# A change to a kernel

A Trainium2 kernel in Tile. Each change is traced through the code before it is run; then its result is given, and at the end why.

## The inputs

From the reference program:

~~~python
D_MODEL = 1024
BATCH = 1
SEQ = 512
DEPTH = 2
GRID_W = 64
CTX_LEN = 256
HEAD_DIM = 64
N_HEADS_A = 8
N_KV_A = 2
N_HEADS_B = 8
N_KV_B = 2
BRANCH_WIDTH = 512
CONV_K = 3
WINDOW = 128
Q_BLOCK = 128
N_BRANCH = 3
N_EXPERTS = 16
EXPERT_HIDDEN = 1024
CAPACITY_FACTOR = 2
ROPE_BASE = 10000.0
EPS = 1e-6
NEG_INF = -1e30
KV_A = N_KV_A * HEAD_DIM
KV_B = N_KV_B * HEAD_DIM
KV_END = 2 * KV_A + 2 * KV_B
OFF_QA = KV_END
OFF_QB = OFF_QA + N_HEADS_A * HEAD_DIM
OFF_CONV = OFF_QB + N_HEADS_B * HEAD_DIM
OFF_GATE = OFF_CONV + 3 * BRANCH_WIDTH
PROJ_WIDTH = OFF_GATE + N_BRANCH * D_MODEL
DEPTH_2 = 1
A_HEAD_DIM = 64
A_HEADS_PER_GROUP = 4
A_GROUPS = ((128, 1), (512, 4), (2048, 16))
A_HEADS = A_HEADS_PER_GROUP * len(A_GROUPS)
A_WIDTH = A_HEADS * A_HEAD_DIM
A_OUT = A_HEADS_PER_GROUP * A_HEAD_DIM
A_ROT_DIM = A_HEAD_DIM // 4
A_ROPE_THETA = 500000.0
B_HEADS = 8
B_NOPE = 64
B_ROPE = 32
B_QK = B_NOPE + B_ROPE
B_V = 64
B_Q_RANK = 512
B_KV_RANK = 256
B_ROPE_THETA = 10000.0
def setup_inputs(seed=0):
    out = dict(first_inputs(seed))
    for name, value in second_inputs(seed + 1).items():
        if name != "x":
            out[name + "_2"] = value
    return out
def setup_inputs(seed=0):
    import zlib
    import numpy as np
    out = dict(_drawn_inputs(seed))
    spreads = {}
    factors = {'g_mix': 3.532,
     'g_ffn': 4.627,
     'qg_a': 8.0,
     'kg_a': 8.0,
     'qg_b': 8.0,
     'kg_b': 8.0,
     'sink_b': 8.0,
     'b_gate_2': 64.0,
     'mla_q_norm_2': 22.68,
     'norm_mix_pre_2': 6.072,
     'mla_kv_norm_2': 8.0,
     'w_o_a_2': 3.127,
     'norm_mix_post_2': 8.0,
     'norm_mlp_pre_2': 8.0,
     'norm_mlp_post_2': 21.702}
    for name, (base, spread) in spreads.items():
        noise = np.random.default_rng([zlib.crc32(name.encode()), seed]).standard_normal(out[name].shape)
        drawn = base * np.exp(spread * noise) if base else spread * noise
        out[name] = __import__('jax').numpy.asarray(drawn.astype(out[name].dtype))
    for name, factor in factors.items():
        out[name] = (out[name] * factor).astype(out[name].dtype)
    return out
~~~

## The kernel

This version passes the check below. Parts that the changes do not touch are left out, as marked.

~~~python
import itertools
from contextlib import ExitStack
import numpy as np
import concourse.bass as bass
import concourse.tile as tile
from concourse import mybir
F32 = mybir.dt.float32
F32R = mybir.dt.float32r
BF16 = mybir.dt.bfloat16
U32 = mybir.dt.uint32
AF = mybir.ActivationFunctionType
ALU = mybir.AluOpType
AX = mybir.AxisListType.X
PSUM = bass.MemoryType.PSUM
DRAM = bass.MemoryType.DRAM
D = 1024
KD = 8
TL = 512
TC = 256
NE = 16
EPS = 1e-6
MASKED = -(2.0 ** 100)
def shape_constants():
# ... lines 24 to 41 left out
    row, col = (n // 64).astype(f), (n % 64).astype(f)
# ... lines 43 to 53 left out
    lat = (r // 64) == (e % 2)
# ... lines 55 to 60 left out
class Kernel:
# ... lines 62 to 67 left out
    def mm3(self, ps, wh, wl, xh, xl, first, last, skip=False):
        mm = self.nc.tensor.matmul
        mm(ps, wh, xh, start=first, stop=False, skip_group_check=skip)
        mm(ps, wh, xl, start=False, stop=False, skip_group_check=skip)
        mm(ps, wl, xh, start=False, stop=last, skip_group_check=skip)
# ... lines 73 to 118 left out
        ps = [self.pd.tile([128, 512], F32, name="d", tag="d") for _ in range(min(n, self.nd))]
        return ps + [self.po.tile([128, 512], F32, name="o", tag="o") for _ in range(n - len(ps))]
    def tm(self, W, nk, c0, ncol, xh, xl, T, consume, arriving=False, pairs=False):
        nt = T // 128
        per = 1024 // ncol
        chunks = [(ch, min(per, nk - ch)) for ch in range(0, nk, per)]
        def product(t, ps, ch, ck, h, l, only=None):
# ... lines 126 to 210 left out
    def spread(self, r, T, tag="oj"):
        nc = self.nc
        ps = self.pt.tile([128, 512], F32, name="rps", tag="t")
        for t in range(T // 128):
            dg = self.sp.tile([128, 128], F32, name="diag", tag="diag", bufs=2)
# ... lines 216 to 222 left out
    def norm(self, x, nk, T, n):
        nc = self.nc
        acc = None
# ... lines 226 to 232 left out
        nt = T // 128
        ps = self.pt.tile([128, 512], F32, name="nps", tag="t")
# ... lines 235 to 242 left out
    def norm_split(self, x, nk, T, A, B, h, l, r=None, rows=None):
# ... lines 244 to 267 left out
        acc = None
# ... lines 269 to 275 left out
        ps = self.pt.tile([128, 512], F32, name="nps", tag="t")
# ... lines 277 to 280 left out
        ps = self.pt.tile([128, 512], F32, name="nps", tag="t")
        self.fold(ps, acc, slice(0, 4))
        self.rstd(r, ps[:, :4], D)
    def fold(self, ps, acc, columns=slice(0, 8)):
# ... lines 285 to 291 left out
        ps = self.pd.tile([128, 512], F32, name="cps", tag="d")
# ... lines 293 to 296 left out
    def constants(self):
        nc, A, cp = self.nc, self.A, self.cp
        self.ident = cp.tile([128, 128], F32, name="ident")
# ... lines 300 to 306 left out
        self.ones = cp.tile([128, 128], F32, name="ones")
# ... lines 308 to 429 left out
    def mcol(self, l, i, p):
        return self.mod[l][:, i, p * 8:p * 8 + 8]
    def load_transposed(self, src, T, dst, tok):
        nc = self.nc
        nt = T // 128
# ... lines 435 to 438 left out
        for t in range(nt):
            xt = tok[:, t]
            for hf in range(2):
# ... lines 442 to 446 left out
                pv = ps.rearrange("p (j f) -> p j f", j=4)
# ... lines 448 to 477 left out
        nc, tp = self.nc, self.tp
        shape = lambda a: a[:, :H * 128].rearrange("p (t h d) -> p t h d", t=2, d=64)
        sq, n = (shape(tp.tile([128, 512], F32, name=nm, tag="hn", bufs=4)) for nm in ("hsq", "hn"))
# ... lines 481 to 497 left out
    def kv_consume(self, gain, kT, V):
        nc = self.nc
        def consume(t, ps):
            raw = self.tp.tile([128, 512], F32, name="kvraw", tag="hn", bufs=4)
            nc.scalar.activation(raw, ps, AF.Copy)
            rv = raw.rearrange("p (t h d) -> p t h d", t=2, d=64)
            n = self.head_norm(rv[:, :, 0:2], 2, gain, t)
            khl = self.tp.tile([128, 4, 2, 2, 64], F32R, name="khl", tag="big", bufs=2)
            nb = n[:, :, None, :].to_broadcast([128, 4, 2, 64])
            nc.scalar.activation(khl[:, :, 0], nb, AF.Copy)
            nc.vector.tensor_sub(khl[:, :, 1], nb, khl[:, :, 0])
            for g in range(2):
                v = V[g][:, t:t + 2].rearrange("p t (a d) -> p t a d", d=64)
                nc.scalar.activation(v[:, :, g], rv[:, :, 2 + g], AF.Copy)
                nc.vector.tensor_sub(v[:, :, 1 - g], rv[:, :, 2 + g], v[:, :, g])
# ... lines 513 to 525 left out
    def q_consume(self, gain, qT):
        nc = self.nc
        def consume(t, ps):
            raw = self.tp.tile([128, 512], F32, name="qraw", tag="hn", bufs=4)
            nc.scalar.activation(raw, ps, AF.Copy)
            n = self.head_norm(raw.rearrange("p (t h d) -> p t h d", t=2, d=64), 4, gain, t)
            qhl = self.tp.tile([128, 8, 2, 64], F32R, name="qhl", tag="big", bufs=2)
# ... lines 533 to 544 left out
    def softmax_head(self, S, s0, s1, sink):
        nc = self.nc
        st = self.sp.tile([128, 4], F32, name="st", tag="st")
        nm, ls, es = st[:, 0:1], st[:, 1:2], st[:, 2:3]
        nc.vector.tensor_reduce(nm, S[:, s0:s1], axis=AX, op=ALU.max, negate=True)
# ... lines 550 to 557 left out
        nc.vector.tensor_scalar(p, p, ls, None, ALU.mult)
        return p
    def pv(self, probs, c, o, v, first, last):
        nc = self.nc
        pt = self.pt.tile([128, 512], F32, name="ppt", tag="t")
        for h in range(4):
            nc.tensor.transpose(pt[:, h * 128:h * 128 + 128], probs[h], self.ident)
# ... lines 565 to 568 left out
        def products():
            nc.tensor.matmul(o, v, ph, start=first, stop=False)
            nc.tensor.matmul(o, v, pl, start=False, stop=last)
        return products
    def join(self, o, g, oh, ol, os_):
        nc = self.nc
        m, c = slice(64 * g, 64 * g + 64), slice(64 - 64 * g, 128 - 64 * g)
# ... lines 576 to 581 left out
    def attend(self, i, g, qT, kT, V, ckT, cV, lat, sink, oh, ol):
# ... lines 583 to 587 left out
        qs = slice(i * 128, i * 128 + 128)
        probs = []
        for h in range(4):
# ... lines 591 to 596 left out
            if nl:
                ks = slice(tiles[0] * 128, tiles[0] * 128 + nl)
# ... lines 599 to 601 left out
                for n, (j, m) in enumerate(ms):
# ... lines 603 to 612 left out
        for c, v in enumerate(chunks):
            products = self.pv([p[:, c * 128:c * 128 + 128] for p in probs], c, o, v, c == 0, c == len(chunks) - 1)
# ... lines 615 to 621 left out
    def conv(self, l, xh, xl, T, oh, ol):
# ... lines 623 to 626 left out
        for hf in range(2):
# ... lines 628 to 631 left out
            def xin(j, ps):
                f = hf * 2 + j
# ... lines 634 to 638 left out
                nc.vector.tensor_scalar(a, u[:, 0:T], cw[:, f:f + 1], None, ALU.mult)
                nc.vector.scalar_tensor_tensor(a, u[:, 1:T + 1], cw[:, 4 + f:5 + f], a, ALU.mult, ALU.add)
                nc.vector.scalar_tensor_tensor(a, u[:, 2:T + 2], cw[:, 8 + f:9 + f], a, ALU.mult, ALU.add)
            def bgate(j, ps):
                f = hf * 2 + j
# ... lines 644 to 646 left out
            yield from self.fm(W, 8, off + 512 + hf * 256, 256, xh, xl, T, cgate)
            yield from self.fm(W, 8, off + 1024 + hf * 256, 256, xh, xl, T, xin)
            yield from self.fm(W, 8, off + hf * 256, 256, xh, xl, T, bgate)
    def branch(self, l, b, xh, xl, T, o, md, g0=0, g1=1024):
        nc = self.nc
        W, Wb = self.A["w_in"][l], self.A["w_branch"][l][b]
        for g in range(g0, g1, 256):
            keep = {}
            def gate(j, ps):
                keep[j] = self.tp.tile([128, T], F32, name="gt", tag="tmp", bufs=5)
                nc.scalar.activation(keep[j], ps, AF.Tanh, scale=0.5)
            def mix(j, ps):
                f = g // 128 + j
                m = keep[j]
                nc.vector.scalar_tensor_tensor(m, m, 1.0, ps, ALU.add, ALU.mult)
# ... lines 662 to 668 left out
    def last_gate(self, l, b, xh, xl, T, gd):
        def gate(j, ps):
            t = self.tp.tile([128, T], F32, name="gt", tag="tmp", bufs=5)
            self.nc.scalar.activation(t, ps, AF.Tanh, scale=0.5)
            self.nc.sync.dma_start(gd[:, j, :], t)
        return self.fm(self.A["w_in"][l], 8, 3072 + b * 1024, 1024, xh, xl, T, gate)
    def last_branch(self, l, b, T, o, gd, md, mh, ml):
        nc = self.nc
        def mix(j, ps):
# ... lines 678 to 681 left out
            nc.vector.scalar_tensor_tensor(m, m, 1.0, ps, ALU.add, ALU.mult)
# ... lines 683 to 685 left out
    def mixer(self, l, lat, x2, x_dram, md, gd, kvc, sink, xpool, h2d, row0, xL=None, others=None):
        nc = self.nc
        T = TL if lat else TC
        nt = T // 128
# ... lines 690 to 694 left out
        def kv_proj(y):
# ... lines 696 to 698 left out
            kT = [self.ap.tile([128, 2, T], F32R, name="kT", tag="kT", bufs=3) for _ in range(2)]
            V = [self.ap.tile([128, nt, 128], F32R, name="V", tag="V", bufs=3) for _ in range(2)]
# ... lines 701 to 711 left out
        def units(y, g, o):
            self.flush()
            qT, (kT, V) = kv["q", g], kv[y]
            tiles = [self.attend(t, g, qT, kT[g], V[g], kvc[y][0][g], kvc[y][1][g], lat, sink if y else None,
                                 o[:, 0], o[:, 1]) for t in range(nt)]
# ... lines 717 to 734 left out
        def attention():
            yield lambda: "front" in done
            for g in range(2):
                yield lambda: ("qa", g) in done
                yield from units(0, g, kv["a"])
                done.add(("a", g))
# ... lines 741 to 745 left out
        def dense():
# ... lines 747 to 750 left out
            if others is None:
                yield from q_proj(0, 0, gain)
                done.add(("qa", 0))
                yield from q_proj(0, 1, gain)
                done.add(("qa", 1))
                yield from ahead(2)
                done.add("front")
            else:
# ... lines 759 to 761 left out
                done.add(("qa", 0))
# ... lines 763 to 768 left out
                done.add("front")
# ... lines 770 to 772 left out
                done.add(("qa", 1))
# ... lines 774 to 784 left out
            done.add(("q", 0))
            yield from c(512, 1024)
            done.add("c")
            yield lambda: ("a", 1) in done
            yield from q_proj(1, 1, gain_b)
            done.add(("q", 1))
# ... lines 791 to 800 left out
        gt = self.sp.tile([128, 8], F32, name="gt1", tag="gt1")
        nc.vector.tensor_scalar(gt, self.mcol(l, i, 2), 0.5, None, ALU.mult)
        put, finish = self.ffn_input(l, lat, T, xn, h2d, row0)
        def residual(j, ps):
            xo = self.tp.tile([128, T], F32, name="xo", tag="tmp", bufs=5)
            nc.sync.dma_start(xo, x_dram[:, j, :])
            nc.vector.scalar_tensor_tensor(xn[:, j, :], ps, gt[:, j:j + 1], xo, ALU.mult, ALU.add)
            put(j)
        self.do(self.fm(self.A["w_out"][l], 8, 0, 1024, mh, ml, T, residual))
        finish()
        return xn
    def ffn_input(self, l, lat, T, x, h2d, row0):
        nc = self.nc
        i = 0 if lat else 1
        nt = T // 128
        A, B = self.mcol(l, i, 4), self.mcol(l, i, 3)
        u = self.op.tile([128, 8, T], F32, name="u", tag="o")
        w3 = self.tp.tile([128, 3, 8, NE], F32, name="wr", tag="hn", bufs=4)
        wr, wb = w3[:, 0], w3[:, 1:]
# ... lines 820 to 827 stand in the diff
                nc.vector.tensor_scalar(dg, self.ident, B[:, hf * 4 + j:hf * 4 + j + 1], None, ALU.mult)
                nc.tensor.matmul(pb[:, j * 128:j * 128 + 128], self.ones, dg, start=True, stop=True)
            nc.scalar.activation(row[hf], pb, AF.Copy)
        pb = self.pt.tile([128, 512], F32, name="bps", tag="t")
        nc.tensor.matmul(pb[:, :NE], self.ones, wb[:, 1, 0], start=True, stop=True)
        nc.vector.tensor_copy(wb[:, 1, 1], pb[:, :NE])
        acc = self.tp.tile([128, 512], F32, name="acc", tag="oj", bufs=1)[:, :T]
        lg = self.po.tile([128, 512], F32, name="o", tag="o")[:, :nt * NE].rearrange("p (t e) -> p t e", e=NE)
        def put(j):
            sq = acc if j == 0 else self.tp.tile([128, 512], F32, name="sq", tag="tmp", bufs=5)[:, :T]
            nc.scalar.activation(sq, x[:, j, :], AF.Square)
            if j:
                nc.vector.tensor_add(acc, acc, sq)
            nc.scalar.activation(u[:, j, :], x[:, j, :], AF.Copy, scale=A[:, j:j + 1])
# ... lines 842 to 847 stand in the diff
            else:
                ps = self.ps.tile([128, 512], F32, name="S", tag="Sc", bufs=2)
            for t in range(nt):
                nc.tensor.matmul(ps[:, t:t + 1], acc[:, t * 128:t * 128 + 128], self.ones[:, 0:1], start=True, stop=True)
            r = self.sp.tile([128, 4], F32, name="nrc", tag="nrc", bufs=2)
# ... lines 853 to 858 stand in the diff
            nc.vector.tensor_reduce(mx[:, 0], aff, axis=AX, op=ALU.max)
            nc.vector.tensor_sub(aff, aff, mx[:, 0, :, None].to_broadcast([128, nt, NE]))
            nc.scalar.activation(aff, aff, AF.Exp)
            nc.vector.tensor_reduce(mx[:, 1], aff, axis=AX, op=ALU.add)
            nc.vector.reciprocal(mx[:, 1], mx[:, 1])
            nc.vector.tensor_mul(aff, aff, mx[:, 1, :, None].to_broadcast([128, nt, NE]))
            self.aff[i] = halves
# ... lines 866 to 871 stand in the diff
                    ps = self.pt.tile([128, 512], F32, name="hpt", tag="t")
                    for j in range(4):
# ... lines 874 to 889 stand in the diff
        nc = self.nc
        T = TL if lat else TC
        i = 0 if lat else 1
        cap = 2 * T // NE
        rep = 128 // cap
        aff = self.aff[i]
        H = T // 2
        if pool is None:
            lg = [self.tp.tile([2 * NE, T], F32, name="lg", tag="tmp", bufs=5)[:, :H] for j in range(3)]
            small = self.tp.tile([2 * NE, 2 * cap + 256], F32, name="topk", tag="hn", bufs=4)
            turn = self.sp.tile([128, 128], F32, name="turn", tag="diag", bufs=2)
        else:
            lg = [pool.tile([2 * NE, T], F32, name=f"lg{j}")[:, :H] for j in range(3)]
            small = pool.tile([2 * NE, 512], F32, name="topk")[:, :2 * cap + 256]
            turn = pool.tile([128, 128], F32, name="turn")
        nc.sync.dma_start(turn, self.A["k_turn"][i])
        pt = self.pd.tile([128, 512], F32, name="apt", tag="d")
        for t in range(H // 128):
            nc.tensor.transpose(pt[:2 * NE, t * 128:t * 128 + 128], aff[:, t].rearrange("p h e -> p (h e)"), self.ident)
        nc.vector.tensor_copy(lg[0], pt[:2 * NE, :H])
        yield
        val, idx = small[:, :cap], small[:, cap:2 * cap].bitcast(U32)
        cur = lg[0]
        for j in range(cap // 8):
            js = slice(j * 8, j * 8 + 8)
            nc.vector.max(val[:, js], cur)
            nc.vector.max_index(idx[:, js], val[:, js], cur)
# ... lines 917 to 922 left out
        nc.vector.tensor_copy(both[:, 0], idx[:, None, :].to_broadcast([2 * NE, rep, cap]))
        nc.vector.tensor_copy(both[:, 1], val[:, None, :].to_broadcast([2 * NE, rep, cap]))
        pt = self.pd.tile([128, 512], F32, name="rpt", tag="d")
        for j in range(2):
            nc.tensor.transpose(pt[:, j * 2 * NE:(j + 1) * 2 * NE], both[:, j].rearrange("e r c -> e (r c)"),
                                self.ident[:2 * NE, :2 * NE])
        ab = self.sp.tile([128, 2, 2, NE], F32, name="ab", tag="ab", bufs=1)
        nc.vector.tensor_copy(ab, pt[:, :4 * NE].rearrange("p (j h e) -> p j h e", j=2, h=2))
        rv = pt[:, 4 * NE:6 * NE].rearrange("p (j e) -> p j e", j=2)
        nc.tensor.matmul(rv, turn, ab[:, :, 1], start=True, stop=True)
        a, b = ab[:, :, 0], ab[:, :, 1]
        route = self.cp.tile([128, 2, NE], F32, name=f"route{i}", tag=f"route{i}")
        nc.vector.tensor_tensor(b[:, 1], a[:, 1], rv[:, 1], ALU.is_ge)
        nc.vector.tensor_tensor(route[:, 1], a[:, 1], rv[:, 1], ALU.max)
        nc.vector.tensor_scalar(b[:, 0], rv[:, 0], float(H), None, ALU.add)
# ... lines 938 to 941 left out
    def slots(self, lat, ctx):
# ... lines 943 to 950 left out
        if ctx is not None:
            nc.vector.tensor_mul(t[:, 1], rm[:, 1], ctx[:, 0])
            cidx = cp.tile([128, NE // 4], F32, name="cidx", tag="cidx")
            nc.vector.tensor_reduce(cidx, t[:, 1].rearrange("p (i j) -> p i j", j=4), axis=AX, op=ALU.add)
            nc.vector.scalar_tensor_tensor(t[:, 1], rm[:, 1], float(TL), t[:, 1], ALU.mult, ALU.add)
            nc.vector.tensor_add(t[:, 0], t[:, 0], t[:, 1])
        gidx = cp.tile([128, NE], U32, name="gidx", tag="gidx")
        nc.vector.tensor_copy(gidx, t[:, 0])
        return gidx, pidx, cidx
    def experts(self, l, xL, xCd, h2d):
        nc, A = self.nc, self.A
        with ExitStack() as es:
            P = lambda n, b, **k: self.pool(es, n, b, **k)
            rp, wp, xp, yp, kp = P("er", 5), P("ew", 3), P("ex", 2), P("ey", 2), P("ek", 1)
            pa, pu, py, pm = (P(n, 1, space=PSUM) for n in ("pa", "pu", "py", "pm"))
            lat, ctx = self.route[0], self.route[1]
            gidx, pidx, cidx = self.slots(lat, ctx)
            iota = kp.tile([128, TL], F32, name="iota")
            nc.scalar.dma_start(iota, A["k_iota"])
            xC = kp.tile([128, 8, TC], F32, name="xCe")
            def product(ps, x, W):
                xh, xl = x
                for c in range(4):
# ... lines 974 to 979 left out
                    for i in range(2):
                        k = c * 2 + i
                        for f in range(2):
                            fs = slice(f * 512, f * 512 + 512)
                            self.mm3(ps[:, fs], xh[:, k, :], xl[:, k, :], h[:, i, fs], lo[:, i, fs], k == 0, k == 7)
                    yield
            def turned(src, nm):
                th = xp.tile([128, 8, 128], F32R, name=nm + "h", tag=nm + "h")
                tl = xp.tile([128, 8, 128], F32R, name=nm + "l", tag=nm + "l")
                src = src if not callable(src) else src()
                for hf in range(2):
                    pt = pm.tile([128, 4, 128], F32, name="ept", tag="d", bufs=2)
                    for j in range(4):
                        k = hf * 4 + j
                        nc.tensor.transpose(pt[:, j], src[:, k * 128:k * 128 + 128], self.ident)
                    ks = slice(hf * 4, hf * 4 + 4)
# ... lines 996 to 998 left out
            def gather(e):
                xs = xp.tile([128, 1024], F32, name="xs", tag="xs")
                nc.gpsimd.indirect_dma_start(out=xs, out_offset=None, in_=h2d,
                                             in_offset=bass.IndirectOffsetOnAxis(ap=gidx[:, e:e + 1], axis=0))
                return xs
            yl = {}
            def put(nm, e, ps, rows, gates, bufs):
# ... lines 1006 to 1010 left out
                nc.scalar.activation(yh[rows], ps[rows], AF.Copy, scale=gt)
                nc.vector.scalar_tensor_tensor(y2[rows], ps[rows], gt, yh[rows].bitcast(F32), ALU.mult, ALU.subtract)
            def one_hot(T, idx, nm):
                hot = xp.tile([128, T], F32R, name=nm, tag=nm, bufs=2 if nm == "hot" else 1)
                nc.vector.tensor_scalar(hot, iota[:, :T], idx, None, ALU.is_equal)
                return hot
            def scatter(parts, T, x, gt2, last):
                acc = xp.tile([128, 1024], F32, name="xs", tag="xs") if last else None
                for f in range(8):
                    fs = slice(f * 128, f * 128 + 128)
                    if last and T == TL and f in (2, 4):
                        wide = (pa, pu)[f // 4].tile([128, 1024], F32, name="scw", tag="au"[f // 4])
                    if last and T == TL and 2 <= f < 6:
                        pt = wide[:, f % 2 * 512:f % 2 * 512 + 512]
                    else:
                        pt = pm.tile([128, 512], F32, name="scp", tag="d", bufs=2)
# ... lines 1027 to 1031 left out
                    nc.vector.scalar_tensor_tensor(x[:, f, :], pt[:, :T], gt2[:, f:f + 1], x[:, f, :], ALU.mult, ALU.add)
                    if last:
                        a = acc[:, f % 2 * T:f % 2 * T + T]
                        sq = xp.tile([128, 1024], F32, name="sa", tag="sa")[:, :T] if f > 1 else a
# ... lines 1036 to 1039 left out
                if last:
                    r = self.r[T] = self.cp.tile([128, 8], F32, name=f"r{T}", tag=f"r{T}")
                    ps = pm.tile([128, 512], F32, name="nps", tag="d", bufs=2)
                    cs = slice(0, T // 128)
                    self.fold(ps, [acc[:, i * T:i * T + T] for i in range(2)], cs)
                    self.rstd(r[:, cs], ps[:, cs], D)
                    yield
            def finish(e, ps):
                q = e // 4
                put(f"yp{e // 2 % 2}", e, ps, slice(64 * (e % 2), 64 * (e % 2) + 64), lat, 2)
                r = (2, 0, 3, 1)[e % 4]
                put("yc", e, ps, slice(32 * r, 32 * r + 32), ctx, 1)
                if e % 4 == 3:
                    parts = [(yl.pop((f"yp{i}", 0)), yl.pop((f"yp{i}", 1)),
                              one_hot(TL, pidx[:, 2 * q + i:2 * q + i + 1], "hot")) for i in range(2)]
                    self.background.append(scatter(parts, TL, xL, self.mcol(l, 0, 5), q == 3))
                    part = (yl.pop(("yc", 0)), yl.pop(("yc", 1)), one_hot(TC, cidx[:, q:q + 1], "hotc"))
                    self.background.append(scatter([part], TC, xC, self.mcol(l, 1, 5), q == 3))
            def run(g, n=4):
                for _ in range(n):
# ... lines 1060 to 1066 left out
            for e in range(-1, NE):
# ... lines 1068 to 1077 left out
                if more:
                    s = xp.tile([128, 1024], F32, name="sa", tag="sa")
# ... lines 1080 to 1094 left out
    def last_experts(self, l, xL, h2d):
        nc, A = self.nc, self.A
        with ExitStack() as es:
            P = lambda n, b, **k: self.pool(es, n, b, **k)
            raws = [(P("era", 8, side="right"), 8), (P("erb", 10, side="right"), 10)]
            raws = itertools.cycle([p for p, n in raws for _ in range(n)])
            kp, yp, xp = P("ek", 1), P("ey", 2), P("ex", 2)
            pa, pu, py, pm = (P(n, 1, space=PSUM) for n in ("pa", "pu", "py", "pm"))
            lat = self.route[0]
            gidx = kp.tile([128, NE // 2], U32, name="gpair")
            nc.vector.tensor_copy(gidx, self.slots(lat, None)[1])
            iota = kp.tile([128, TL], F32, name="iota")
            nc.scalar.dma_start(iota, A["k_iota"])
            halves = (slice(0, 64), slice(64, 128))
            stretch = lambda a: a.rearrange("r (c p i) -> r c i p", c=2, i=2)
            ordered = lambda a: a.rearrange("r (c i p) -> r c i p", c=2, i=2)
            def product(ps, x, W):
                for c in range(4):
                    raw = next(raws).tile([128, 2, 1024], F32, name="eraw")
                    nc.sync.dma_start(raw, W[c * 256:c * 256 + 256, :].rearrange("(p i) f -> p i f", i=2))
                    for i in range(2):
                        k = c * 2 + i
                        for j in range(2):
# ... lines 1118 to 1134 stand in the diff
                for m in range(4):
                    nc.tensor.transpose(pt[:, m], s[:, m * 128:m * 128 + 128], self.ident)
                a = xp.tile([128, 4, 128], F32, name="at", tag="at")
# ... lines 1138 to 1144 stand in the diff
                        nc.tensor.matmul(pts[m], ys[f0 // 4][:, m * 128:m * 128 + 128], hot, start=True, stop=True)
                    for m in range(4):
                        f = f0 + m
                        nc.vector.scalar_tensor_tensor(xL[:, f, :], pts[m], gt2[:, f:f + 1], xL[:, f, :], ALU.mult, ALU.add)
                        if last:
                            a = acc[:, f % 2 * TL:f % 2 * TL + TL]
                            sq = xp.tile([128, TL], F32, name="sq", tag="s") if f > 1 else a
                            nc.scalar.activation(sq, xL[:, f, :], AF.Square)
                            if f > 1:
                                (nc.gpsimd if f % 2 == 0 else nc.vector).tensor_add(a, a, sq)
                    yield
                if last:
                    r = self.r[TL] = self.cp.tile([128, 8], F32, name=f"r{TL}", tag=f"r{TL}")
                    ps = pm.tile([128, 512], F32, name="nps", tag="d", bufs=5)
                    cs = slice(4, 8)
                    self.fold(ps, [acc[:, i * TL:i * TL + TL] for i in range(2)], cs)
                    self.rstd(r[:, cs], ps[:, cs], D)
                    yield
            def finish(e, ps):
                ys = []
                for j, m in enumerate(halves):
                    y = yp.tile([128, 512], F32R, name="y", tag=f"y{j}")
                    gt = lat[m, 1, e:e + 1]
                    nc.scalar.activation(y[m], ps[m], AF.Copy, scale=gt)
                    nc.vector.scalar_tensor_tensor(y[halves[1 - j]], ps[m], gt, y[m].bitcast(F32), ALU.mult, ALU.subtract)
                    ys.append(y)
                hot = xp.tile([128, TL], F32R, name="hot", tag="hot")
                nc.vector.tensor_scalar(hot, iota, lat[:, 0, e:e + 1], None, ALU.is_equal)
                self.background.append(scatter(ys, hot, self.mcol(l, 0, 5), e == NE - 1))
            def run(g, n=4):
                for _ in range(n):
# ... lines 1176 to 1178 left out
            xs = pair(0)
            pga = acc(pa, "pga")
            run(product(pga, xs[0], A["w_e_gate"][l, 0]))
            s = None
            for e in range(-1, NE):
                more = e + 1 < NE
                if e >= 0 and more:
                    pga = acc(pa, "pga")
                    g = product(pga, xs[e + 1], A["w_e_gate"][l, e + 1])
# ... lines 1188 to 1192 left out
                if more:
                    s = xp.tile([128, 512], F32, name="s", tag="s")
                    nc.scalar.activation(ordered(s), stretch(pga), AF.Silu)
                if e + 2 < NE and e % 2 == 0:
                    xs += pair(e // 2 + 1)
# ... lines 1198 to 1201 left out
                if more:
                    pup = acc(pu, "pup")
                    run(product(pup, xs[e + 1], A["w_e_up"][l, e + 1]))
                    nc.vector.tensor_mul(ordered(s), ordered(s), stretch(pup))
# ... lines 1206 to 1210 left out
    def open_dense(self, es, d=3, t=2, nraw=2, nw=3, **k):
# ... lines 1212 to 1214 left out
        self.tp, self.sp = self.pool(es, "tmp", 2), self.pool(es, "small", 4)
        if not k:
            self.wps = [(self.pool(es, "w", 3), nraw, nw)]
        self.pt, self.ps = self.pool(es, "pt", t, space=PSUM), self.pool(es, "ps", 1, space=PSUM)
        self.pd, self.po = self.pool(es, "pd", d, space=PSUM), self.pool(es, "po", 1, space=PSUM)
    def attention_pools(self, es, **k):
        self.ap, self.pp, self.hp = self.pool(es, "at", **k), self.pool(es, "pp", 2, **k), self.pool(es, "hp", 2, **k)
    def first_block(self):
        nc, A = self.nc, self.A
        dp = self.dp
        xLd = dp.tile([128, 8, TL], F32, name="xLd")
        xCd = dp.tile([128, 8, TC], F32, name="xCd")
        mLd = dp.tile([128, 8, TL], F32, name="mLd")
        mCd = dp.tile([128, 8, TC], F32, name="mCd")
        gLd = dp.tile([128, 8, TL], F32, name="gLd")
# ... lines 1230 to 1235 stand in the diff
        xL = None
        for l in range(2):
            first = l == 0
            with ExitStack() as es:
                if first:
                    kvp = self.pool(es, "ckv")
                with ExitStack() as e1:
                    self.open_dense(e1)
                    self.hx, self.op = self.pool(e1, "hx"), self.pool(e1, "o")
                    if not first:
                        kvp = self.pool(e1, "ckv")
                    self.attention_pools(e1, side="right")
                    if first:
# ... lines 1249 to 1251 left out
                    if first:
# ... lines 1253 to 1256 left out
                        nc.vector.tensor_scalar(sinks[:, 1], sinks[:, 0], -1.0, None, ALU.mult)
# ... lines 1258 to 1263 left out
                    def arrive():
                        xc = self.ap.tile([128, 8, TC], F32, name="xC", tag="qT", bufs=2)
                        def lat(rows):
                            self.norm_split(xL, 8, TL, self.mcol(l, 0, 1), self.mcol(l, 0, 0), hl[0], hl[1], r, rows)
                        if first:
                            tok = [self.hx.tile([128, 4, D], F32, name="tok", tag="x" + c) for c in "hl"]
                            ada = self.first_ada(self.op.tile([128, 4, 1024], F32, name="wada", tag="o"))
                            for _ in self.load_transposed(A["x"][0], TL, xL, tok[0]):
                                pass
                            ctx = self.load_transposed(A["ctx"][0], TC, xc, tok[1])
# ... lines 1274 to 1277 left out
                            for _ in ctx:
# ... lines 1279 to 1282 left out
                        if first:
# ... lines 1284 to 1297 left out
                        for c in (range(4), range(4, 8)):
                            self.norm_split(xc, 8, TC, self.mcol(l, 1, 1), self.mcol(l, 1, 0), h[:, 0], h[:, 1], r, c)
                            yield
                        if first:
# ... lines 1302 to 1306 left out
                    if first:
# ... lines 1308 to 1311 left out
                    xL = self.mixer(l, True, hl, xLd, mLd, gLd, kvc, sink, self.xlp, h2d, 0, xL, arrive())
                if first:
                    with ExitStack() as e1:
# ... lines 1315 to 1330 left out
                        xC = self.mixer(0, False, [hh, hl], xCd, mCd, gCd, kvc, sink, xcp, h2d, TL)
                        self.drain()
                        nc.gpsimd.dma_start(xCd, xC)
            if first:
                self.experts(l, xL, xCd, h2d)
            else:
                self.last_experts(l, xL, h2d)
# ... lines 1338 to 1345 left out
    def small_rotary(self, x, tab, t, half):
        nc = self.nc
        H = x.shape[1]
        w = self.sp.tile([128, 2, 128], F32, name="rot", tag="rot", bufs=2)
        w = w[:, :, :H * 2 * half].rearrange("p i (h d) -> p i h d", h=H)
        a, b = w[:, 0], w[:, 1]
        cos = tab[:, t, 0, None, :].to_broadcast([128, H, half])
        sin = tab[:, t, 1, None, :].to_broadcast([128, H, half])
# ... lines 1354 to 1374 left out
    def dilated_heads(self, jp, hh, hl, pool, r, r8, parts):
# ... lines 1376 to 1382 left out
        def rotated(t, ps, scale):
            raw = self.tp.tile([128, 384], F32, name="draw", tag="hn", bufs=4)
            nc.scalar.activation(raw, ps, AF.Copy, scale=scale[:, t:t + 1])
# ... lines 1386 to 1388 left out
        def q(t, ps):
            v = rotated(t, ps, r8)
            hl_ = self.pp.tile([128, 6, 2, 64], F32R, name="dq", tag="big", bufs=2)
# ... lines 1392 to 1395 left out
        def k(t, ps):
            v = rotated(t, ps, r)
            for c in range(0, 6, 2):
                hl_ = self.pp.tile([128, 4, 2, 64], F32R, name="dk", tag="big", bufs=2)
                nb = v[:, c:c + 2, None, :].to_broadcast([128, 2, 2, 64])
# ... lines 1401 to 1405 left out
        def val(t, ps):
            raw = self.tp.tile([128, 384], F32, name="vraw", tag="hn", bufs=4)
            nc.scalar.activation(raw, ps, AF.Copy, scale=r[:, t:t + 1])
# ... lines 1409 to 1411 left out
        for nm in parts:
# ... lines 1413 to 1419 left out
            for ch in range(0, 8, 2):
                h, l = self.load_w_seg(W, ch, 2, c0, 128, 3, 256)
                for t in range(4):
                    for kk in range(2):
                        ts = slice(t * 128, t * 128 + 128)
# ... lines 1425 to 1430 left out
    def pv_chunk(self, blocks, o, vs, first, last):
        nc = self.nc
        pt = self.pt.tile([128, 512], F32, name="ppt", tag="t")
        for i in range(4):
            nc.tensor.transpose(pt[:, i * 128:i * 128 + 128], blocks[i], self.ident)
# ... lines 1436 to 1440 left out
        def products():
            for i, v in enumerate(vs):
                cs = slice(i * n, i * n + n)
                nc.tensor.matmul(o[:, cs], v, ph[:, cs], start=first, stop=False, skip_group_check=True)
                nc.tensor.matmul(o[:, cs], v, pl[:, cs], start=False, stop=last, skip_group_check=True)
        return products
    def join_head(self, o, par, oh, ol):
        nc = self.nc
        m, c = slice(64 * par, 64 * par + 64), slice(64 - 64 * par, 128 - 64 * par)
# ... lines 1450 to 1455 left out
    def dilated_attend(self, par, qT, kT, V, oh, ol, ready):
        nc = self.nc
        probs = []
        for c in range(4):
            cs = slice(c * 128, c * 128 + 128)
            S = self.ps.tile([128, 1024], F32, name="S", tag="S")
            for g, c0, ks, m0, n in ((0, 0, slice(0, 512), (3 - c) * 128, 512), (1, 512, cs, 896, 128),
# ... lines 1463 to 1484 left out
    def gate2(self, a, hh, hl, rb, gd):
        nc = self.nc
        def put(j, ps):
            g = self.tp.tile([128, TL], F32, name="g2", tag="tmp", bufs=5)
            nc.vector.tensor_mul(g, ps, rb)
            nc.scalar.activation(g, g, AF.Tanh, scale=0.5, bias=self.hb[:, a * 8 + j:a * 8 + j + 1])
            nc.sync.dma_start(gd[a][:, j, :], g)
        return self.fm(self.A["w_in_2"], 8, 3104 + a * 1024, 1024, hh, hl, TL, put)
    def mla_latents(self, hh, hl, r, vec, kpe, rq, rk, ld):
        nc, W = self.nc, self.A["w_in_2"]
        for c0, n, off, rr in ((2304, 4, 24, rq), (2816, 2, 28, rk)):
            acc = self.tp.tile([128, TL], F32, name="lacc", tag="lacc", bufs=1)
            def put(j, ps):
# ... lines 1498 to 1501 left out
                h, l = (self.tp.tile([128, TL], F32R, name="lt", tag="tmp", bufs=5) for _ in range(2))
                g = vec[:, off + j:off + j + 1]
                nc.scalar.activation(h, ps, AF.Copy, scale=g)
                nc.vector.scalar_tensor_tensor(l, ps, g, h.bitcast(F32), ALU.mult, ALU.subtract)
# ... lines 1506 to 1509 left out
            for t in range(4):
                nc.tensor.matmul(ps[:, t:t + 1], acc[:, t * 128:t * 128 + 128], self.ones[:, 0:1], start=True, stop=True)
# ... lines 1512 to 1516 left out
        ps = self.pd.tile([128, 512], F32, name="d", tag="d")
# ... lines 1518 to 1522 left out
        pt = self.pt.tile([128, 512], F32, name="kpt", tag="t")
        for t in range(4):
            nc.tensor.transpose(pt[:, t * 32:t * 32 + 32], kr[:32, t * 128:t * 128 + 128], self.ident[:32, :32])
        kf = self.tp.tile([128, 4, 32], F32, name="kf", tag="tmp", bufs=5)
        nc.vector.tensor_mul(kf, pt[:, :128].rearrange("p (t d) -> p t d", d=32), r[:, :, None].to_broadcast([128, 4, 32]))
# ... lines 1528 to 1531 left out
    def mla_heads(self, n, qn, kn, kpe, rq, rk, pool, heads):
# ... lines 1533 to 1543 left out
        def q(t, ps):
            raw = self.tp.tile([128, 384], F32, name="mraw", tag="hn", bufs=4)[:, :192]
            nc.scalar.activation(raw, ps, AF.Copy, scale=rq[:, t:t + 1])
# ... lines 1547 to 1549 left out
        def kv(t, ps):
            x = pool.tile([128, 2, 2, 96], F32R, name="mhl", tag="mhl", bufs=4)
            nc.gpsimd.tensor_copy(x[:, :, :, 64:], kpe[:, :, t, None, :].to_broadcast([128, 2, 2, 32]))
            pv, rt = ps.rearrange("p (h d) -> p h d", h=2), rk[:, t:t + 1]
# ... lines 1554 to 1563 left out
    def mla_scores(self, h, qT, kT, V, probs):
        nc = self.nc
        scale = 96.0 ** -0.5
# ... lines 1567 to 1593 left out
    def second_block(self, x):
# ... lines 1595 to 1600 left out
        with ExitStack() as es:
# ... lines 1602 to 1608 left out
            with ExitStack() as e1:
                op = self.pool(e1, "o2")
                hx, kp = self.pool(e1, "hx", side="right"), self.pool(e1, "rope2")
# ... lines 1612 to 1618 left out
                r8, rq, rk = (rr[:, i] for i in range(3))
# ... lines 1620 to 1649 left out
                with ExitStack() as e2:
# ... lines 1651 to 1653 left out
                    qn = [hx.tile([128, 8, TL], F32R, name="lat", tag=t)[:, :4] for t in ("xh", "xl")]
# ... lines 1655 to 1658 left out
                    def attend():
                        pv = iter(())
                        for h in range(9):
# ... lines 1662 to 1670 left out
                            if h < 8:
                                pv = self.mla_values(h % 2, heads[n][2], probs, oB[:, 0, n], oB[:, 1, n])
# ... lines 1673 to 1697 left out
                acc = self.tp.tile([128, TL], F32, name="acc", tag="lacc", bufs=1)
# ... lines 1699 to 1710 left out
            with ExitStack() as e1:
# ... lines 1712 to 1725 left out
                def tokens():
                    self.column_rstd(h, r2)
                    yield
                    for t in range(4):
                        for hf in range(2):
                            pt = self.pt.tile([128, 512], F32, name="hpt", tag="t")
                            for j in range(4):
                                nc.tensor.transpose(pt[:, j * 128:j * 128 + 128], h[:, hf * 4 + j, t * 128:t * 128 + 128],
                                                    self.ident)
                            o = self.tp.tile([128, 512], F32, name="htok", tag="tmp", bufs=5)
                            nc.scalar.activation(o, pt, AF.Copy)
                            nc.sync.dma_start(hd[t * 128:t * 128 + 128, hf * 512:hf * 512 + 512], o)
                            yield
                    keep.append(self.xlp.tile([128, 4, 1024], F32, name="htok", tag="x"))
                    nc.sync.dma_start(keep[0], hd.rearrange("(t p) f -> p t f", p=128))
                    yield
                self.background, self.ticks, self.period = [tokens()], -4, 1
                acc = self.tp.tile([128, TL], F32, name="acc", tag="lacc", bufs=1)
                gff = vec[:, 46:54]
                turned = []
                for g in range(4):
# ... lines 1747 to 1753 left out
                    def add(j, ps):
# ... lines 1755 to 1821 left out
~~~

## The check

Each version is built for the chip and then run in the instruction-level simulator with its race detector on. The run must end, and the outputs must be finite and agree with the reference within bounds. A version can fail by a data race, a semaphore race, a deadlock, NaN or inf, wrong values, a read of memory that it has not written, or a refusal by the build. The simulator fills memory that was never written with NaN and refuses most reads of bytes that still belong to an earlier tile. Tile gives a tile its slot at its first write; tiles of one tag take their slots in the order in which the code first writes them, while other ready work may be reordered; a deadlock over slots is found when the kernel is built. The race detector takes semaphore waits and drains, with what follows from them, as order. Queue order serves between TensorE's matmuls and transposes, except in the row-tile case below; on another engine it does not order a compute instruction's write after an earlier compute instruction's read, whatever the distance. It also counts as data races, when nothing orders them, two engines on one PSUM bank and 32-partition quadrant, reads included; two matmuls from different row tiles of one tiling mode into one bank and quadrant; and two Pool instructions in which different Q7 cores both read or both write the same 16 partitions, the cores being counted from each operand's start partition. A wait on an engine's compute instruction covers its earlier compute instructions. Most reads of SBUF or PSUM bytes last written under another tensor's name are refused, padding included.

## Change 1, to the kernel above

~~~diff
--- before.py
+++ after.py
@@ -820,8 +820,8 @@
         nc.scalar.dma_start(wr, self.A["w_router"][l].rearrange("(k p) e -> p k e", p=128))
         nc.vector.tensor_mul(wb[:, 0], wr, B[:, :, None].to_broadcast([128, 8, NE]))
         nc.vector.tensor_reduce(wb[:, 1, 0], wb[:, 0].rearrange("p k e -> p e k"), axis=AX, op=ALU.add)
-        row = [self.tp.tile([128, 512], F32, name="brow", tag="hn", bufs=4) for _ in range(2)]
-        for hf in range(2):
+        row = [self.tp.tile([128, 512], F32, name="brow", tag="hn", bufs=4) for _ in range(2)] if l == 0 else []
+        for hf in range(len(row)):
             pb = self.pt.tile([128, 512], F32, name="bps", tag="t")
             for j in range(4):
                 dg = self.sp.tile([128, 128], F32, name="diag", tag="diag", bufs=2)
@@ -842,6 +842,24 @@
             for t in range(nt):
                 nc.tensor.matmul(lg[:, t], u[:, j, t * 128:t * 128 + 128], wr[:, j, :], start=j == 0 and t == 0,
                                  stop=j == 7 and t == nt - 1, skip_group_check=True)
+            if l == 1 and j % 4 == 3:
+                tokens(j // 4)
+        def tokens(hf):
+            for t0 in range(0, nt, 2):
+                tok = self.tp.tile([128, 2, 512], F32, name="tok", tag="big", bufs=2)
+                for t in range(2):
+                    ps = self.pt.tile([128, 512], F32, name="hpt", tag="t")
+                    for j in range(4):
+                        nc.tensor.transpose(ps[:, j * 128:j * 128 + 128],
+                                            u[:, hf * 4 + j, (t0 + t) * 128:(t0 + t) * 128 + 128], self.ident)
+                    ov = tok[:, t].rearrange("t (c i p) -> t c i p", c=2, i=2)
+                    pv = ps.rearrange("t (c p i) -> t c i p", c=2, i=2)
+                    if t == 0:
+                        nc.scalar.activation(ov, pv, AF.Copy)
+                    else:
+                        nc.vector.tensor_copy(ov, pv)
+                nc.gpsimd.dma_start(self.h3d[t0 * 128:t0 * 128 + 256, hf * 512:hf * 512 + 512]
+                                    .rearrange("(t p) f -> p t f", p=128), tok)
         def finish():
             if lat:
                 ps = self.ps.tile([128, 1024], F32, name="S", tag="S")
@@ -853,6 +871,8 @@
             self.rstd(r[:, :nt], ps[:, :nt], D)
             halves = self.cp.tile([128, nt // 2, 2, NE], F32, name="aff", tag=f"aff{i}")
             aff = halves.rearrange("p t h e -> p (t h) e")
+            if l == 1:
+                nc.gpsimd.dma_start(self.h3d[:, D:D + 1].rearrange("(t p) o -> p t o", p=128), r[:, :nt, None])
             for t in range(nt):
                 nc.vector.scalar_tensor_tensor(halves[:, t % (nt // 2), t // (nt // 2)], lg[:, t], r[:, t:t + 1], wb[:, 1, 1], ALU.mult, ALU.add)
             mx = self.sp.tile([128, 2, nt], F32, name="mx", tag="mx", bufs=1)
@@ -866,6 +886,8 @@
             if i == 1 or l == 1:
                 for _ in self.top_k(lat):
                     pass
+            if l == 1:
+                return
             for t in range(nt):
                 tok = self.tp.tile([128, 1024], F32, name="tok", tag="big", bufs=2)
                 for hf in range(2):
@@ -874,16 +896,11 @@
                         nc.tensor.transpose(ps[:, j * 128:j * 128 + 128], u[:, hf * 4 + j, t * 128:t * 128 + 128],
                                             self.ident)
                     o = tok[:, hf * 512:hf * 512 + 512]
-                    if i == l == 0:
+                    if i == 0:
                         nc.vector.scalar_tensor_tensor(o, ps, r[:, t:t + 1], row[hf], ALU.mult, ALU.add)
-                    elif l == 0:
+                    else:
                         nc.scalar.activation(o, ps, AF.Copy, scale=r[:, t:t + 1])
                         nc.gpsimd.tensor_add(o, o, row[hf])
-                    else:
-                        ov = o.rearrange("t (c i p) -> t c i p", c=2, i=2)
-                        pv, rv = (a.rearrange("t (c p i) -> t c i p", c=2, i=2) for a in (ps, row[hf]))
-                        nc.scalar.activation(ov, pv, AF.Copy, scale=r[:, t:t + 1])
-                        nc.gpsimd.tensor_add(ov, ov, rv)
                 nc.gpsimd.dma_start(h2d[row0 + t * 128:row0 + t * 128 + 128, :], tok)
         return put, finish
     def top_k(self, lat, pool=None):
@@ -1118,17 +1135,32 @@
                             nc.tensor.matmul(ps[halves[j], :], x(k), raw[:, i, j * 512:j * 512 + 512], start=k == 0,
                                              stop=k == 7, skip_group_check=True)
                     yield
+            first = kp.tile([128, 2], U32, name="gfirst")
+            nc.vector.tensor_copy(first, lat[:, 0, 0:2])
+            B = self.mcol(l, 0, 3)
+            row = kp.tile([128, 1024], F32, name="brow")
+            for hf in range(2):
+                pb = pm.tile([128, 512], F32, name="bps", tag="d", bufs=5)
+                for j in range(4):
+                    dg = xp.tile([128, 128], F32, name="diag", tag="diag")
+                    nc.vector.tensor_scalar(dg, self.ident, B[:, hf * 4 + j:hf * 4 + j + 1], None, ALU.mult)
+                    nc.tensor.matmul(pb[:, j * 128:j * 128 + 128], self.ones, dg, start=True, stop=True)
+                nc.scalar.activation(ordered(row[:, hf * 512:hf * 512 + 512]), stretch(pb), AF.Copy)
             def pair(n):
-                xs = xp.tile([128, 1024], F32, name="xs", tag="xs")
-                nc.gpsimd.indirect_dma_start(out=xs, out_offset=None, in_=h2d,
-                                             in_offset=bass.IndirectOffsetOnAxis(ap=gidx[:, n:n + 1], axis=0))
+                xs = xp.tile([128, D + 8], F32, name="xs", tag="xs", bufs=1)
                 x = xp.tile([128, 8, 128], F32, name="xt", tag="xt")
-                for hf in range(2):
-                    pt = pm.tile([128, 4, 128], F32, name="ept", tag="d", bufs=5)
-                    for j in range(4):
-                        k = hf * 4 + j
-                        nc.tensor.transpose(pt[:, j], xs[:, k * 128:k * 128 + 128], self.ident)
-                    nc.scalar.activation(x[:, hf * 4:hf * 4 + 4], pt, AF.Copy)
+                for i, h in enumerate(halves if n == 0 else (slice(0, 128),)):
+                    idx = first[:64, i:i + 1] if n == 0 else gidx[:, n:n + 1]
+                    nc.gpsimd.indirect_dma_start(out=xs[h], out_offset=None, in_=self.h3d,
+                                                 in_offset=bass.IndirectOffsetOnAxis(ap=idx, axis=0))
+                for h in halves if n == 0 else (slice(0, 128),):
+                    nc.vector.scalar_tensor_tensor(xs[h, :D], xs[h, :D], xs[h, D:D + 1], row[h], ALU.mult, ALU.add)
+                    for hf in range(2):
+                        pt = pm.tile([128, 4, 128], F32, name="ept", tag="d", bufs=5)
+                        for j in range(4):
+                            k = hf * 4 + j
+                            nc.tensor.transpose(pt[:, j, h], xs[h, k * 128:k * 128 + 128], self.ident[h, h])
+                        nc.scalar.activation(x[:, hf * 4:hf * 4 + 4, h], pt[:, :, h], AF.Copy)
                 return [lambda k, h=h: x[:, k, h] for h in halves]
             def turned(s):
                 pt = pm.tile([128, 4, 128], F32, name="apt", tag="d", bufs=5)
@@ -1138,7 +1170,7 @@
                 nc.scalar.activation(a, pt, AF.Copy)
                 return lambda k: a[:, k % 4, halves[k // 4]]
             def scatter(ys, hot, gt2, last):
-                acc = xp.tile([128, 1024], F32, name="xs", tag="xs") if last else None
+                acc = xp.tile([128, D + 8], F32, name="xs", tag="xs", bufs=1) if last else None
                 for f0 in (0, 4):
                     pts = [pm.tile([128, 512], F32, name="scp", tag="d", bufs=5) for _ in range(4)]
                     for m in range(4):
@@ -1230,6 +1262,7 @@
         gCd = dp.tile([128, 8, TC], F32, name="gCd")
         hCd = [dp.tile([128, 8, TC], F32, name=f"hCd{i}") for i in range(2)]
         h2d = dp.tile([TL + TC, D], F32, name="h2d")
+        self.h3d = dp.tile([TL, D + 8], F32, name="h3d")
         self.vec, self.mod = {}, {}
         for l in range(2):
             self.mod[l] = self.cp.tile([128, 2, 48], F32, name=f"mod{l}")
~~~

### Trace

1. Inventory, in the diff's order.
   - `ffn_input` head: at l == 1 `row` is empty, so the two `brow` tiles (tag "hn") and their `diag`/`bps` work go.
   - `put`: at l == 1, after j = 3 and j = 7, `tokens(j // 4)` runs. It touches `u`, tag "big" (2 slots), tag "t" in `self.pt`, and `self.h3d` columns 0..1023.
   - `finish`: at l == 1 a Pool DMA writes r into `self.h3d[:, D:D + 1]`, then `return` skips the old token loop. The l == 0 branches keep their meaning.
   - `last_experts`: adds `gfirst`, `brow` (kp), `diag` (xp) and `bps` (pm tag "d"). `pair` gathers rows of D + 8 into `xs` (now bufs=1), applies scale and bias, and transposes by halves when n == 0.
   - `scatter`: `acc` takes the shape [128, D + 8], bufs=1.
   - `first_block`: allocates `h3d` as [TL, D + 8] = [512, 1032] in DRAM.

2. Removed `brow`. Is `row` still read at l == 1? Its readers are in the token loop, now behind `if l == 1: return`. `range(len(row))` is `range(0)`. The router bias `wb[:, 1, 1]` comes from a separate `bps` tile that stays. At l == 0, `i == 0` selects what `i == l == 0` selected. Closed.

3. `tokens` by hand. At l == 1 the mixer is called with lat True, so nt = 4. Call hf = 0 follows put(3): `u[:, 0..3]` exist, t0 = 0 and 2. Call hf = 1 follows put(7). That makes four `tok` tiles over two "big" slots, each freed by its own DMA. Each `tok` is 2 x 512 x 4 = 4096 bytes, as the old [128, 1024] tile was. Both halves `tok[:, 0]` (ScalarE) and `tok[:, 1]` (VectorE) are written before the DMA. Each `hpt` is one bank, and Tile orders its reader against the transposes. The open `lg` group is in `self.po`, another bank, so these transposes do not clear its bits.

4. Does the feature order agree between token and bias? The token goes from "(c p i)" to "(c i p)", so position (c, i, p) holds feature 256c + 2p + i within the half. The new `row` is written by `ordered(row[...])` from `stretch(pb)`, the same permutation. `ones`^T times diag(B) gives B on every partition. The removed code used the same order for `ov`, `pv` and `rv`. The result xs * r + B equals the old ps * r + row. Closed on values.

5. The r column. `self.rstd(r[:, :nt], ...)` precedes `nc.gpsimd.dma_start(self.h3d[:, D:D + 1]...`. Both sides have shape [128, 4, 1], and column 1024 is filled for all 512 rows. The DMA's source tile stays held until it has been read, since Tile releases a tile after all accessors.

6. The gather. `xs[h]` is [64, 1032] for n = 0 and `xs` is [128, 1032] later, with `in_=self.h3d`, whose row is 1032 elements. Who wrote each column of that row? `h3d` is a name new in this diff, so every writer is in the diff.
   - Columns 0..511: `tokens(0)`, rows 0..255 and 256..511.
   - Columns 512..1023: `tokens(1)`.
   - Column 1024: the r DMA.
   - Columns 1025..1031: no writer.

   The indirect DMA copies whole rows: `out=xs[h]` has no column slice, and neither has `in_=self.h3d`. Every gathered row therefore reads 7 elements, 28 bytes, that the kernel has not written, for n = 0 through 7. These bytes hold the simulator's NaN fill.

7. Do those NaN reach arithmetic? The reads of `xs` are `xs[h, :D]`, `xs[h, D:D + 1]` and `xs[h, k * 128:k * 128 + 128]` with k at most 7, all inside 0..1024. The final `acc` uses columns 0..1023 after its own writes. So outputs would stay finite. The source read still falls under the check's own clause, a read of memory that it has not written, and it happens at the first gather on every schedule.

8. Indices. `first` copies `lat[:, 0, 0:2]` to U32. With cap = 64 and rep = 2, partitions 0..63 hold one expert's 64 indices, so `first[:64, i:i + 1]` gives expert i its rows and partitions 64i..64i+63 of `xs` receive them. The product takes `x[:, k, h]` per half, which agrees. Values stay below 512, so rows are in bounds.

9. Half transposes. For the second half, input `xs[64:128, ...]` and identity `ident[64:128, 64:128]` start on partition 64, giving row tiles of 64 rows at 0 and 64. Do two row tiles share a bank? Each (h, hf) pair takes its own `ept` tile, four tiles. With two `bps` before them, six tiles cross five slots; the sixth takes `bps` 0's slot after its ScalarE read. Two live tiles never share a bank. Within a tile all four transposes have one row tile. ScalarE reads only `pt[:, :, h]`, the written columns. The row tile follows from the operands' start partition, as the Trainium skill's TensorE page states. Closed.

10. VectorE's new `scalar_tensor_tensor` reads `xs[h, :D]`, `row[h]` and the scalar `xs[h, D:D + 1]`, all SBUF and starting in one quadrant. That avoids the hang on two SBUF inputs from different quadrants that the skill's VectorE page describes. Output is in place at equal addresses.

11. Slots of `xs` with bufs=1. `pair(n + 1)` writes after the transposes of `pair(n)` have read, a forward dependence. The last `pair` call is n = 7, at e = 12 (`e + 2 < NE` and e even). `acc` is first written in the scatter of e = 15. No cycle follows.

12. Space. Old `xs` took 2 x 4096 = 8192; new takes 4128. Added: `brow` 4096, `diag` 1024, `gfirst` padded to 32. Growth is 1088 bytes per partition. The contents of `cp` and some pools are left out, so the total cannot be formed. PSUM tags do not grow: "d" stays five banks.

13. Weighing. Layout, indices, row tiles and slots close. The one place that does not is step 6: columns 1025..1031 of `h3d` are gathered with no writer, with certainty and before any later effect. Step 7 shows the bytes go unused, so a check that looks only at values that enter arithmetic would let it through; this is the main uncertainty. By the clause as worded, the forecast is a refusal at the first gather of `last_experts` for reading memory never written.

Verdict before the run: it reads memory that it has not written, or goes out of bounds (chance of passing: 42 in 100).

### Result

The version produced NaN or inf.

~~~text
NonfiniteError: h3d_72 has 448 nan elements, 0.6782945736434108% of the runs that the gather moves
~~~

## Trying a fix

Step 6 found it: `h3d_72` is the `h3d` tile, and 448 NaN elements are 64 rows times the 7 unwritten columns 1025 to 1031, 0.678% of 64 x 1032, the first gather. A repair must write them; widening the r store keeps the gather's row layout.

~~~diff
--- before.py
+++ after.py
@@ -873,5 +873,7 @@
             aff = halves.rearrange("p t h e -> p (t h) e")
             if l == 1:
-                nc.gpsimd.dma_start(self.h3d[:, D:D + 1].rearrange("(t p) o -> p t o", p=128), r[:, :nt, None])
+                rw = self.sp.tile([128, 128], F32, name="rw", tag="diag", bufs=2)[:, :nt * 8].rearrange("p (t o) -> p t o", o=8)
+                nc.vector.tensor_copy(rw, r[:, :nt, None].to_broadcast([128, nt, 8]))
+                nc.gpsimd.dma_start(self.h3d[:, D:D + 8].rearrange("(t p) o -> p t o", p=128), rw)
             for t in range(nt):
                 nc.vector.scalar_tensor_tensor(halves[:, t % (nt // 2), t // (nt // 2)], lg[:, t], r[:, t:t + 1], wb[:, 1, 1], ALU.mult, ALU.add)
~~~

The r store now covers columns 1024 to 1031 of all 512 rows, so each 1032-element row is written before a gather, and column 1024 still holds r. The staging tile takes a slot of tag "diag", which `turn` in `top_k` already uses in this pool, so the space total does not grow and its DMA frees it. The remaining risk is a fault later in `last_experts` that the stopped run never reached. Chance of passing: 86 in 100.

The patched version passed the check.

The passing run confirms that giving columns 1025 to 1031 a writer cures the fault for the check; the patched version was not run on a chip. No part of the change is given up; one VectorE copy and, in each row, seven unused copies of r are added. These copies enter no arithmetic, so by the code the patch only quiets the check and leaves the kernel's results as they were. "A repair must write them" is too strong: a gather that leaves those columns out is another place to mend, untried here.

## Why change 1 failed

The rule comes from the check: memory never written holds NaN, and the message counts NaN in what the gather moves, used or not. Before the change `pair` gathered from `h2d`, whose rows are exactly D wide and are filled whole by the token DMA. A chip run would likely not be harmed (not run): the extra columns enter no arithmetic, and `acc` writes its columns before reading them.

On a chip. Only the checker objects to this; by the code and the pages no harm to the result on a chip follows (not run).

The trace in hindsight. Step 6 decided it: "Columns 1025..1031: no writer". One step is false in its report: step 13 forecast "a refusal at the first gather of `last_experts` for reading memory never written", while the message is a `NonfiniteError` that counts nan elements. The doubt that step 13 draws from step 7 is settled: the check counts what the gather moves, used or not. The recount of step 12, 1088 bytes, stands.

Steps 5 and 8 rest partly on left-out lines, the body of `rstd` and the end of `top_k`. The patched version passed, so steps 4, 9 and 11, whose lines it keeps, hold in the simulator; that settles nothing about the chip.

To carry over. When a DRAM scratch row is gathered whole by an indirect DMA, padding included, list a writer for every column of the row, because this check counts NaN in all that the gather moves, even in columns nothing reads afterwards.
